# A change to a kernel

A Trainium2 kernel in raw Bass for eight cores. Each change is traced through the code before it is run; then its result is given, and at the end why.

## The inputs

From the reference program:

~~~python
D_MODEL = 1024
BATCH = 1
SEQ = 256
DEPTH = 2
N_A = DEPTH // 2
N_B = DEPTH - N_A
S5_GROUP = 16
S5_WIDTH = D_MODEL
S5_GROUPS = S5_WIDTH // S5_GROUP
S5_STATE = 64
HEAD_DIM = 64
N_HEADS = D_MODEL // HEAD_DIM
N_KV_HEADS = 4
Q_PER_KV = N_HEADS // N_KV_HEADS
WINDOW = 128
ATTN_BLOCK = 128
ROPE_THETA = 10000.0
PEER_HEADS = 8
PEER_KEY_DIM = 128
PEER_HALF = PEER_KEY_DIM // 2
PEER_N_KEYS = 128
PEER_N_EXPERTS = PEER_N_KEYS * PEER_N_KEYS
PEER_TOPK = 16
PEER_TOKEN_BLOCK = 128
N_COND = 6 * DEPTH + 4
RMS_EPS = 1e-6
NEG_INF = -1e30
kernel_name = "yoco_s5_swa_sink_peer_adaln"
_drawn_inputs = setup_inputs
def setup_inputs(seed: int = 0) -> dict:
    key = jax.random.key(seed)
    ks = jax.random.split(key, 32)
    f32 = jnp.float32
    B, S, D = BATCH, SEQ, D_MODEL
    def nrm(k, shape, s):
        return jax.random.normal(k, shape, f32) * s
    G, P, C = S5_GROUPS, S5_STATE, S5_GROUP
    n = jnp.arange(P, dtype=f32)
    return {
        "x": nrm(ks[0], (B, S, D), 1.0),
        "c": nrm(ks[1], (B, D), 1.0),
        "positions": jnp.broadcast_to(jnp.arange(S, dtype=jnp.int32)[None, :], (B, S)),
        "w_cond": nrm(ks[2], (D, N_COND * D), 0.5 * D ** -0.5),
        "b_cond": nrm(ks[3], (N_COND * D,), 0.02),
        "norm_mix": 1.0 + nrm(ks[4], (DEPTH, D), 0.02),
        "norm_ffn": 1.0 + nrm(ks[5], (DEPTH, D), 0.02),
        "s5_w_in": nrm(ks[6], (N_A, D, S5_WIDTH), D ** -0.5),
        "s5_a_re": -0.5 + nrm(ks[7], (N_A, G, P), 0.01),
        "s5_a_im": math.pi * n + nrm(ks[8], (N_A, G, P), 0.01),
        "s5_log_dt": jax.random.uniform(ks[9], (N_A, G), f32, math.log(1e-3), math.log(1e-1)),
        "s5_b_re": nrm(ks[10], (N_A, G, P, C), (2 * C) ** -0.5),
        "s5_b_im": nrm(ks[11], (N_A, G, P, C), (2 * C) ** -0.5),
        "s5_c_re": nrm(ks[12], (N_A, G, C, P), P ** -0.5),
        "s5_c_im": nrm(ks[13], (N_A, G, C, P), P ** -0.5),
        "s5_d": nrm(ks[14], (N_A, G, C), 1.0),
        "s5_w_glu": nrm(ks[15], (N_A, S5_WIDTH, S5_WIDTH), S5_WIDTH ** -0.5),
        "s5_b_glu": nrm(ks[16], (N_A, S5_WIDTH), 0.02),
        "s5_w_out": nrm(ks[17], (N_A, S5_WIDTH, D), S5_WIDTH ** -0.5),
        "kv_norm": 1.0 + nrm(ks[18], (D,), 0.02),
        "w_kv": nrm(ks[19], (D, 2 * N_KV_HEADS * HEAD_DIM), D ** -0.5),
        "attn_w_q": nrm(ks[20], (N_B, D, N_HEADS * HEAD_DIM), D ** -0.5),
        "attn_sinks": nrm(ks[21], (N_B, N_HEADS), 0.5),
        "attn_w_o": nrm(ks[22], (N_B, N_HEADS * HEAD_DIM, D), (N_HEADS * HEAD_DIM) ** -0.5),
        "peer_w_q": nrm(ks[23], (DEPTH, D, PEER_HEADS * PEER_KEY_DIM), D ** -0.5),
        "peer_sub_keys": nrm(ks[24], (DEPTH, PEER_HEADS, 2, PEER_N_KEYS, PEER_HALF), PEER_HALF ** -0.5),
        "peer_u": nrm(ks[25], (DEPTH, PEER_N_EXPERTS, D), D ** -0.5),
        "peer_v": nrm(ks[26], (DEPTH, PEER_N_EXPERTS, D), 1.0),
        "final_norm": 1.0 + nrm(ks[27], (D,), 0.02),
    }
def setup_inputs(seed=0):
    import zlib
    import numpy as np
    out = dict(_drawn_inputs(seed))
    spreads = {}
    factors = {'norm_mix': 3.529,
     's5_a_re': 22.349,
     's5_b_glu': 5.266,
     'kv_norm': 7.239,
     'attn_sinks': 64.0,
     'final_norm': 9.979}
    for name, (base, spread) in spreads.items():
        noise = np.random.default_rng([zlib.crc32(name.encode()), seed]).standard_normal(out[name].shape)
        drawn = base * np.exp(spread * noise) if base else spread * noise
        out[name] = jnp.asarray(drawn.astype(out[name].dtype))
    for name, factor in factors.items():
        out[name] = (out[name] * factor).astype(out[name].dtype)
    return out
~~~

## The kernel

This version passes the check below. Parts that the changes do not touch are left out, as marked.

~~~python
from contextlib import ExitStack
import concourse.bass as bass
from concourse import mybir
import numpy as np
F32 = mybir.dt.float32
I32 = mybir.dt.int32
U32 = mybir.dt.uint32
BF16 = mybir.dt.bfloat16
ALU = mybir.AluOpType
ACT = mybir.ActivationFunctionType
AX = mybir.AxisListType
CORES = 8
P = 128
D = 1024
KC = D // P
T = 256
OWN = T // CORES
HEADS = 8
TOPK = 16
PAIRS = 32
SLOTS = 4
# ... lines 22 to 26 left out
QUAD = P // OWN
SEEN = 5
# ... lines 29 to 34 left out
EXPERT_SLOTS = HEADS * TOPK // QUAD
# ... lines 36 to 40 left out
GATHERS = 13
ORDER = [(_k, _g, _s) for _g in range(SEEN + 1) for _k in "uv" for _s in range(EXPERT_SLOTS)]
GATHER_AT = {which: n for n, which in enumerate(ORDER)}
USED = {}
_count = {"dot": 0, "sum": 0}
for _k in "uv":
    for _g in range(SEEN + 1):
        for _s in range(EXPERT_SLOTS):
# ... lines 49 to 52 left out
CHAIN = [("attn_q", 8), ("w_kv", 4), ("w_o", 8), ("peer_q1", 8)]
CHAIN_AT = {"attn_q": 0, "w_kv": 8, "w_o": 12, "peer_q1": 20}
CHAIN_SLOTS = 8
CHAIN_PLACE = {}
for _name, _slots, _use in (("attn_q", range(8), 1), ("w_kv", range(4), 2), ("w_o", range(4, 8), 2)):
    for _m, _k in enumerate(_slots):
        CHAIN_PLACE[_name, _m] = (_k, _use)
LAST_OF_0 = 2 * SEEN * EXPERT_SLOTS - GATHERS
LATE_ROWS = [("w_o", _m) for _m in range(4, KC)] + [("peer_q1", _m) for _m in range(KC)]
LATE_PLACE = {_which: (LAST_OF_0 + _i) % GATHERS for _i, _which in enumerate(LATE_ROWS)}
COND_GROUPS = [(0, 1), (2, 3, 4), (5, 6, 7), (12, 13), (8, 9, 10), (11, 14, 15)]
PE_COLS = 16
FIRST_COLS = 16
EARLY_COLS = 43
OWN_COLS = 3
COND_SLOTS = OWN_COLS + 4
EARLY_WITH = [0] * 8 + [2, 0, 0, 5, 6, 2, 2, 2, 2, 2, 2] + [1] * 13
GLU_COLS, OUT_COLS, QUERY_COLS = (1, 1, 1, 1, 2, 2, 1, 1), (1, 1, 1, 1, 1, 1, 1, 1), (1, 2, 1, 2, 1, 1, 1, 1)
BEFORE_GLU, BEFORE_QUERY = 12, 3
# ... lines 72 to 77 stand in the diff
        COND_AT[_n] = len(COND_AT)
COND_FIRST = [sum(len(g) for g in COND_GROUPS[:k]) * KC for k in range(len(COND_GROUPS) + 1)]
AT = {_name: sum(_count for _, _count in STREAM[:_i]) for _i, (_name, _) in enumerate(STREAM)}
# ... lines 81 to 83 left out
        self.eng, self.sem, self.n = eng, sem, 0
# ... lines 85 to 87 left out
    def sync(self):
        self.eng.wait_ge(self.sem, self.n)
def build(nc, x_t, own_mask_d, c_col_d, c_row_d, b_cond, norms, ident_d, time_d, w_cond0, w_cond, w_in, w_glu, w_out,
          s5_lam, s5_b, s5_c, s5_d, b_glu, peer_wq0, keys_d, u_tab0, u_tab1, v_tab0, v_tab1,
          w_kv, attn_wq, w_o, peer_wq1, small_d, pos_d, out_t):
    ctx = ExitStack()
    with ctx:
        def sb(name, shape, dt=F32, c=ctx):
            return c.enter_context(nc.sbuf_tensor(name, shape, dt))
        def sem(name):
            return ctx.enter_context(nc.semaphore(name))
# ... lines 99 to 101 left out
        own_mask = sb("own_mask", [P, T])
        cond = sb("cond", [P, P])
        bcond = sb("bcond", [P, P])
        norm_sb = sb("norm_sb", [P, 6, KC])
        gs = sb("gs", [P, 6, KC])
        c_row = sb("c_row", [P, D])
        c_col = sb("c_col", [P, KC])
        cring = sb("cring", [P, OWN_COLS, D])
        eps_sb = sb("eps_sb", [P, 3])
# ... lines 111 to 116 stand in the diff
            n = 1
            for s in shape:
                n *= s
            v = big[:, at:at + n]
            if dt is not None:
                v = v.bitcast(dt)
            if len(shape) == 2:
                return v.rearrange("p (a b) -> p a b", a=shape[0])
            if len(shape) == 3:
                return v.rearrange("p (a b c) -> p a b c", a=shape[0], b=shape[1])
            if len(shape) == 4:
                return v.rearrange("p (a b c d) -> p a b c d", a=shape[0], b=shape[1], c=shape[2])
            return v
# ... lines 130 to 133 left out
        cond0 = [area(at, D) for at in (26624, 27648, 28672, 29696, 16384, 17408)]
# ... lines 135 to 137 left out
        b_wide = [area(at, 2, PAIRS, 32) for at in (14336, 12288)]
# ... lines 139 to 142 left out
        cond_rows = area(30720, 2, 512)
# ... lines 144 to 148 left out
        gathered = area(2560, GATHERS, D)
# ... lines 150 to 155 left out
        h_tok = area(20480, 2, D)
        spread = area(22528, 2, EXPERT_SLOTS, OWN)
        y_tok = area(24576, D)
# ... lines 159 to 170 left out
        id_f = area(r_at + 448, EXPERT_SLOTS)
        ids = area(r_at + 900, 3, EXPERT_SLOTS, dt=U32)
        gate = area(r_at + 740, 2, 2, TOPK)
        act_sum = area(r_at + 804, 2, EXPERT_SLOTS)
# ... lines 175 to 186 left out
        angle = area(32064, 5, 3, 32)
        rsin, rcos = angle[:, 3], angle[:, 4]
        h_kv = area(0, KC, P)
# ... lines 190 to 195 stand in the diff
        tt = sb("tt", [P, STEPS_N], c=s5_mem)
        sm = sb("sm", [P, 78, PAIRS], c=s5_mem)
        prod = sb("prod", [P, 2, 1024], c=s5_mem)
# ... lines 199 to 205 stand in the diff
        part = [prod[:, k].rearrange(half_of, c=2, a=PAIRS) for k in range(2)]
        by_cos, by_sin = (prod[:, k, 0:512].rearrange(half_of, c=4, a=2) for k in range(2))
        turned, state = wz[:, 0], wz[:, 1]
# ... lines 209 to 213 left out
        NORM_MEM = [([squares[:, 0], squares[:, 1]], norm0[:, 0], norm0[:, 1])] + \
            [([sq[:, 0:4], sq[:, 4:8]], std, rstd)] * 4
        late = ExitStack()
        cond_late = sb("cond_late", [P, COND_SLOTS - OWN_COLS, D], c=late)
        chain_late = sb("chain_late", [P, 4, D], c=late)
        late.close()
        cond_slot = [cring[:, k] for k in range(OWN_COLS)] + [cond_late[:, k] for k in range(COND_SLOTS - OWN_COLS)]
        chain_slot = [ring[:, k].rearrange("p a b -> p (a b)") for k in range(SLOTS)] + \
            [chain_late[:, k] for k in range(CHAIN_SLOTS - SLOTS)]
        sb("late_rest", [P, 8 * D])
        late = ExitStack()
        sb("below_scan_cols", [P, 128], c=late)
        scan_cols = sb("scan_cols", [P, 2, D], c=late)
        late.close()
        EARLY_AGAIN = 11
        act_gelu = sb("act_gelu", [P, 2, EXPERT_SLOTS])
        kT = sb("kT", [P, 4, KEYS_N])
        vN = sb("vN", [P, 2, 256])
        h_own = sb("h_own", [P, KC, OWN])
        q_own = sb("q_own", [P, KC, OWN])
# ... lines 234 to 241 stand in the diff
        upper = ctx.enter_context(nc.psum_tensor("upper", [P, 2, 512], F32))
        bank = [lower[:, 0], lower[:, 1], *(inner[:, q] for q in range(4)), upper[:, 0], upper[:, 1]]
        s_const = sem("s_const")
# ... lines 245 to 259 left out
        s_cdone = sem("s_cdone")
# ... lines 261 to 312 left out
        s_cond = [sem(f"s_cond{i}") for i in range(COND_SLOTS)]
        s_chain = [sem(f"s_chain{i}") for i in range(CHAIN_SLOTS)]
        s_late = sem("s_late")
        s_used = sem("s_used")
# ... lines 317 to 342 left out
        s_oev = sem("s_oev")
        s_hf = sem("s_hf")
        s_pqtok = sem("s_pqtok")
# ... lines 346 to 351 stand in the diff
            [(gathered[:, k], (s_pulse, KC)) for k in range(5)] + [(gathered[:, k], (s_y, KC)) for k in range(5, 9)] + \
            [(gathered[:, k], (s_cdone, 7)) for k in range(9, 11)]
        TOGETHER = 7
        s_early_first = sem("s_early_first")
        s_early = [s_early_first] * TOGETHER + [sem(f"s_early{i}") for i in range(TOGETHER, len(early_place))]
        SOURCE = {"w_in": w_in, "w_glu": w_glu, "w_out": w_out, "peer_q0": peer_wq0,
                  "w_kv": w_kv, "attn_q": attn_wq, "w_o": w_o, "peer_q1": peer_wq1}
        U_TAB, V_TAB = (u_tab0, u_tab1), (v_tab0, v_tab1)
        MIX0, FFN0, KVN, MIX1, FFN1, FINAL = range(6)
        SCALE = [1, 4, 13, 7, 10, 15]
        SHIFT = [0, 3, 12, 6, 9, 14]
        def vec(n, ch):
            return cond[:, COND_AT[n] * KC + ch:COND_AT[n] * KC + ch + 1]
        def done(name):
            return s_used, CHAIN_AT[name] + dict(CHAIN)[name]
        def summed(g):
            return s_vsum, USED["v", g, EXPERT_SLOTS - 1][1]
        def vec8(n, width):
            return cond[:, COND_AT[n] * KC:COND_AT[n] * KC + KC].unsqueeze(2).broadcast_to([P, KC, width])
        def window(g):
            a = T - OWN * (g % SEEN + 1)
# ... lines 373 to 384 stand in the diff
            sp.dma_start(lam[:], s5_lam).then_inc(s_lam, 16)
            sp.dma_start(c_col[:], c_col_d).then_inc(s_ccol, 16)
            sp.dma_start(xT[:], x_t).then_inc(s_const, 16)
            sp.dma_start(own_mask[:], own_mask_d).then_inc(s_const, 16)
            sp.dma_start(small, small_d).then_inc(s_small, 16)
            sp.dma_start(pos_i, pos_d).then_inc(s_small, 16)
            def load_first(i):
                if i >= len(cond0):
                    sp.wait_ge(s_cpe, i - len(cond0) + 1)
                sp.dma_start(cond0[i % len(cond0)], w_cond0[i]).then_inc(s_c0[i % len(cond0)], 16)
            for i in range(16):
                load_first(i)
            def load_block(n):
                if n >= SLOTS:
                    sp.wait_ge(s_plain, n - SLOTS + 1)
                name, m = BLOCKS[n]
                sp.dma_start(ring[:, n % SLOTS].rearrange("p a b -> p (a b)"), SOURCE[name][m])\
                    .then_inc(s_slot[n % SLOTS], 16)
            def load_early(i):
                k, use = early_at(i)
                if use > 1:
                    sp.wait_ge(s_cdone, i - EARLY_AGAIN + 1 + FIRST_COLS - PE_COLS)
                elif early_place[k][1]:
                    sp.wait_ge(*early_place[k][1])
                sp.dma_start(early_place[k][0], w_cond[i]).then_inc(s_early[k], 16)
# ... lines 410 to 414 left out
            for n in range(SLOTS, len(BLOCKS)):
                if n == AT["peer_q0"]:
                    sp.wait_ge(s_plain, AT["w_out"])
                    sp.dma_start(KEYS, keys_d[0]).then_inc(s_keys, 16)
                load_block(n)
                for _ in range(EARLY_WITH[n]):
                    load_early(early)
# ... lines 422 to 433 stand in the diff
                    sp.wait_ge(s_used, k + 1)
                sp.dma_start(chain_slot[k], SOURCE[name][m]).then_inc(s_chain[k], 16)
            def load_late(i):
                name, m = LATE_ROWS[i]
                by, count = USED[ORDER[LAST_OF_0 + i]]
                sp.wait_ge({"dot": s_dot, "sum": s_vsum}[by], count)
                sp.dma_start(gathered[:, LATE_PLACE[name, m]], SOURCE[name][m]).then_inc(s_late, 16)
            column = EARLY_COLS
            def load_columns(n):
                nonlocal column
                for _ in range(n):
                    load_column(column)
                    column += 1
# ... lines 447 to 449 left out
            sp.wait_ge(s_cdone, OWN_COLS + FIRST_COLS - PE_COLS)
            load_columns(OWN_COLS)
            for m in range(SLOTS):
                sp.wait_ge(s_plain, len(BLOCKS) - SLOTS + m + 1)
                load_chain("attn_q", m)
            sp.wait_ge(s_plain, len(BLOCKS))
            load_rows("attn_q", range(SLOTS, 8))
            load_columns(PHASE_COLS[1] - OWN_COLS)
            load_columns(PHASE_COLS[2])
            load_columns(PHASE_COLS[3])
            sp.wait_ge(s_sc, SEEN)
            sp.dma_start(KEYS, keys_d[1]).then_inc(s_keys, 16)
# ... lines 462 to 471 stand in the diff
        @block.gpsimd
        def _(pool):
# ... lines 474 to 477 left out
            nc.gpsimd.memset(c_pad[:], 0.0).then_inc(s_ones, 1)
            nc.gpsimd.memset(halves[:], 0.0).then_inc(s_ones, 1)
            pool.wait_ge(s_ones, 6)
            nc.gpsimd.memset(halves[0:64, 0:1], 1.0).then_inc(s_ones, 1)
            pool.wait_ge(s_ones, 7)
            nc.gpsimd.memset(halves[64:P, 1:2], 1.0).then_inc(s_ones, 1)
# ... lines 484 to 492 left out
            for n, (table, g, s) in enumerate(ORDER):
                if table == "u" and s % TOPK == 0:
                    pool.wait_ge(s_ids, 2 * g + s // TOPK + 1)
                if n >= GATHERS:
                    by, count = USED[ORDER[n - GATHERS]]
                    pool.wait_ge(used[by], count)
# ... lines 499 to 503 left out
        def _(act):
# ... lines 505 to 512 left out
            nc.scalar.activation(c_pad[:, :, 0], c_col[:], ACT.Silu).then_inc(s_silu, 1)
# ... lines 514 to 519 left out
            for dst, src in ((bcond[:], b_cond), (norm_sb[:], norms), (ident[:], ident_d)):
# ... lines 521 to 528 left out
            def root(k):
                act.wait_ge(s_ms, k + 1)
                width = T if k == 0 else KEYS_N
                nc.scalar.activation(NORM_MEM[k][1][:, 0:width], bank[6][:, 0:width], ACT.Sqrt, scale=1.0 / D,
# ... lines 533 to 538 left out
            def evacuate(m):
                act.wait_ge(s_plain, m + 1)
                nc.scalar.copy(uT[:, m].rearrange("p i k -> p k i"),
# ... lines 542 to 547 left out
            def into_out(i):
                for m in range(4):
                    act.wait_ge(s_into, 4 * i + m + 1)
                    nc.scalar.copy(into_state[:, i, 2 * m:2 * m + 2].rearrange("p a b c -> p (a b c)"), bank[m][:, :])\
                        .then_inc(s_intoev, 1)
            def row_out(n):
                act.wait_ge(s_cpe, 8 * n + 8)
                nc.scalar.copy(cond_rows[:, n], bank[4 + n][:, :]).then_inc(s_rows, 1)
            def c_out(k):
                act.wait_ge(s_cset, k)
                src = (c_part if k % 2 else part[0])
                for g in range(2):
                    rows = slice(64 * g, 64 * g + 64)
                    nc.scalar.copy(c_wide[rows, k, :, :, 16 * g:16 * g + 16], src[rows]).then_inc(s_cwide, 1)
            def decay_of(ch):
                if ch >= 2:
                    act.wait_ge(s_scan, ch - 1)
                nc.scalar.copy(decay[:, ch % 2, :, 1:STEPS_N],
# ... lines 566 to 568 left out
            for half in range(2):
                nc.scalar.activation(NORM_MEM[0][0][half], xT[:, half * 4:half * 4 + 4], ACT.Square)\
# ... lines 571 to 594 left out
            for g in range(2):
                rows = slice(64 * g, 64 * g + 64)
                nc.scalar.copy(c_wide[rows, 0, 0, :, 16 * g:16 * g + 16], c_in[rows, 0]).then_inc(s_cwide, 1)
# ... lines 598 to 612 left out
            for half in range(2):
                nc.scalar.copy(direct[:, 4 * half:4 * half + 4].rearrange("p a b c -> p (a b c)"), bank[6 + half][:, :])\
# ... lines 615 to 629 left out
            for m in range(8):
                act.wait_ge(s_plain, AT["peer_q0"] + m + 1)
                nc.scalar.copy(qT[:, m, SEE], bank[m % 2][:, 0:KEYS_N]).then_inc(s_q0, 1)
            def scores_out(g):
                act.wait_ge(*((s_hf, 1) if g == SEEN else (s_hfull, KC)))
                nc.scalar.copy(sq_part.rearrange("p a (q t) -> p a q t", q=QUAD),
                               hT[:, :, window(g)].unsqueeze(2).broadcast_to([P, KC, QUAD, OWN])).then_inc(s_hrep, 1)
                act.wait_ge(s_sc, g + 1)
                nc.scalar.copy(SC[g % 2].rearrange("p a b c -> p (a b c)"), bank[SCORE_BANK][:, :]).then_inc(s_scev, 1)
                act.wait_ge(s_ht, g + 1)
                if g >= 2:
                    act.wait_ge(s_dot, EXPERT_SLOTS * (g - 1))
                for half in range(2):
                    nc.scalar.copy(h_tok[:, g % 2, half * 512:half * 512 + 512], bank[TOK_BANKS[half]][:, :])\
# ... lines 644 to 647 left out
            def gelu_experts(g):
                act.wait_ge(s_dot, EXPERT_SLOTS * (g + 1))
                nc.scalar.activation(act_gelu[:, g % 2], act_sum[:, g % 2], ACT.Gelu_apprx_tanh).then_inc(s_egelu, 1)
            def tokens_out(n, banks, ready, count):
                act.wait_ge(ready, count)
                if n:
                    act.wait_ge(s_yt, n)
                for half in range(1 if n >= SEEN - 1 else 2):
                    nc.scalar.copy(y_tok[:, half * 512:half * 512 + 512], bank[banks[half]][:, :]).then_inc(s_ytok, 1)
            def part_norm(n, width):
                nc.scalar.activation(warm[:], eps_sb[:, 2:3], ACT.Sqrt)
                act.wait_ge(s_pms, n + 1)
                nc.scalar.activation(std_part[:, 0:width], bank[TURN_BANK][:, 0:width], ACT.Sqrt, scale=1.0 / D,
                                     bias=eps_sb[:, 2:3]).then_inc(s_pstd, 1)
            def values_out(part, width, ready, src):
                act.wait_ge(*ready)
                nc.scalar.copy(vN[0:width, part], bank[src][0:width, 256:512]).then_inc(s_vtok, 1)
            def keys_out(part, width):
# ... lines 666 to 671 stand in the diff
            for g in range(SEEN):
                if g == 3:
                    act.wait_ge(*done("attn_q"))
                    for half in range(2):
                        nc.scalar.copy(y_tok[:, half * 512:half * 512 + 512], bank[SUM_BANKS[half]][:, :]).then_inc(s_qparts, 1)
# ... lines 677 to 694 left out
                if g == 3:
                    act.wait_ge(s_qt, 1)
                    nc.scalar.copy(q_own[:].rearrange("p a t -> p (a t)"), bank[TURN_BANK][:, 0:KC * OWN])\
                        .then_inc(s_qtev, 1)
                if g < SEEN - 1:
                    tokens_out(g, SUM_BANKS, *summed(g))
            tokens_out(SEEN - 1, SUM_BANKS, *summed(SEEN - 1))
            part_norm(2, OWN)
            act.wait_ge(*done("w_kv"))
            nc.scalar.copy(y_tok[:, 0:512], bank[KV_BANK][:, :]).then_inc(s_kvparts, 1)
# ... lines 705 to 710 left out
            nc.scalar.activation(esink, esink, ACT.Exp).then_inc(s_p, 1)
            act.wait_ge(s_pt, 1)
            nc.scalar.copy(pT[0].rearrange("p a b -> p (a b)"), bank[0][:, :]).then_inc(s_ptev, 1)
# ... lines 714 to 726 stand in the diff
        @block.vector
        def _(dve):
            v = nc.vector
            st = Steps(dve, s_dve)
            def do(ins):
                st.add(ins)
                st.sync()
            def cond_column(col, blk):
                v.scalar_tensor_tensor(blk, blk, 1.0, c_row[:], ALU.mult, ALU.mult, accum_out=cond[:, col:col + 1])\
                    .then_inc(s_cdone, 1)
            early = 0
            def early_columns(n):
                nonlocal early
                for _ in range(n):
                    k, use = early_at(early)
                    dve.wait_ge(s_early[k], 16 * TOGETHER if k < TOGETHER else 16 * use)
                    cond_column(early + FIRST_COLS, early_place[k][0])
                    early += 1
            def cond_bias(group):
                dve.wait_ge(s_cdone, COND_FIRST[group + 1] - PE_COLS)
                cols = slice(COND_FIRST[group], COND_FIRST[group + 1])
                do(v.tensor_tensor(cond[:, cols], cond[:, cols], bcond[:, cols], ALU.add))
            def scales(which):
                at = COND_AT[SCALE[which]] * KC
                st.add(v.scalar_tensor_tensor(gs[:, which], cond[:, at:at + KC], 1.0, norm_sb[:, which], ALU.add, ALU.mult))
            def inverse_root(k):
                _, root_k, rstd_k = NORM_MEM[k]
# ... lines 754 to 941 left out
            dve.wait_ge(s_cdone, 24 - PE_COLS)
# ... lines 943 to 946 left out
            dve.wait_ge(s_cdone, 40 - PE_COLS)
# ... lines 948 to 998 left out
            def dots(g, meanwhile=None):
                dve.wait_ge(s_htok, 2 * g + 2)
                for s in range(EXPERT_SLOTS):
                    n = GATHER_AT["u", g, s]
                    k = n % GATHERS
                    dve.wait_ge(s_got[k], 16 * (n // GATHERS + 1))
                    count = USED["u", g, s][1]
                    if count > 2:
                        dve.wait_ge(s_dot, count - 2)
                    v.scalar_tensor_tensor(dump[count % 2], gathered[:, k], 1.0, h_tok[:, g % 2], ALU.mult, ALU.mult,
                                           accum_out=act_sum[:, g % 2, s:s + 1]).then_inc(s_dot, 1)
                    if meanwhile is not None:
                        meanwhile(s)
# ... lines 1012 to 1018 left out
            def half_out(n, banks, ready, count):
                dve.wait_ge(ready, count)
                dve.wait_ge(s_yt, n)
                v.tensor_copy(y_tok[:, 512:1024], bank[banks[1]][:, :]).then_inc(s_ytok, 1)
            def x_update(n, toks, which):
                dve.wait_ge(s_yt, n + 1)
                do(v.tensor_tensor(x_add, bank[TURN_BANK][:, 0:KC * OWN].rearrange("p (a t) -> p a t", a=KC),
                                   vec8(which, OWN), ALU.mult))
                v.tensor_tensor(xT[:, :, toks], xT[:, :, toks], x_add, ALU.add).then_inc(s_xup, 1)
            def late_column(i):
                slot, arrived, count = late_place(i)
                dve.wait_ge(arrived, count)
                cond_column(i + FIRST_COLS, slot)
# ... lines 1032 to 1036 left out
            def part_root(n, toks, width):
                dve.wait_ge(s_pstd, n + 1)
                do(v.reciprocal(rstd_part[:, 0:width], std_part[:, 0:width]))
                do(v.tensor_tensor(sq_part[:, :, 0:width], xT[:, :, toks],
                                   rstd_part[:, 0:width].unsqueeze(1).broadcast_to([P, KC, width]), ALU.mult))
# ... lines 1042 to 1069 left out
            column = EARLY_COLS
            def late_columns(n):
                nonlocal column
                for _ in range(n):
                    late_column(column)
                    column += 1
# ... lines 1076 to 1088 left out
            def queries_turned():
                dve.wait_ge(s_qown, 1)
                dve.wait_ge(s_rtrig, 2)
                for half in range(2):
                    if half:
                        dve.wait_ge(s_qrot, 2)
                    rotated(bank[TOK_BANKS[half]][0:OWN, :], 8, OWN, 2,
                            [(q_tok[0:OWN, half * 512:half * 512 + 512].rearrange("p (a b) -> p a b", a=8), s_qrot)])
# ... lines 1097 to 1112 left out
            for g in range(SEEN):
                dots(g, beside(g))
# ... lines 1115 to 1118 left out
                if g + 1 < SEEN:
                    route(g + 1)
                    late_columns(PHASE_COLS[g])
                if g == 0:
                    dve.wait_ge(s_cdone, 48 - PE_COLS)
                    do(v.tensor_tensor(cond[:, 40:48], cond[:, 40:48], bcond[:, 40:48], ALU.add))
                if g == 1:
                    dve.wait_ge(s_cdone, 64 - PE_COLS)
                    do(v.tensor_tensor(cond[:, 48:64], cond[:, 48:64], bcond[:, 48:64], ALU.add))
                    scales(MIX1)
                    st.sync()
                if g == 2:
                    part_root(0, window(SEEN), OWN)
                    part_modulate(MIX1, h_own[:], OWN, s_hq)
                if g == 3:
                    cond_bias(3)
# ... lines 1135 to 1149 stand in the diff
                st.add(v.scalar_tensor_tensor(
                    probs[:, 2 * half:2 * half + 2], bank[6 + half][:, 0:2 * KEYS_N].rearrange("p (a b) -> p a b", a=2),
                    0.125, masks.unsqueeze(1).broadcast_to([P, 2, KEYS_N]), ALU.mult, ALU.add))
# ... lines 1153 to 1157 left out
            v.tensor_tensor(esink, sinks, rowm, ALU.subtract).then_inc(s_sm, 1)
            dve.wait_ge(s_p, 5)
            do(v.tensor_tensor(rsum, rsum, esink, ALU.add))
# ... lines 1161 to 1188 stand in the diff
            x_update(SEEN + 1, window(SEEN), 11)
            part_squares(window(SEEN), OWN, SEEN + 2)
            part_root(4, window(SEEN), OWN)
            part_modulate(FINAL, h_own[:], OWN, s_final)
        @block.tensor
        def _(pe):
            mm = nc.tensor.matmul
            def arrived(name, m):
                n = AT[name] + m
                pe.wait_ge(s_slot[n % 4], 16 * (n // 4 + 1))
            def product(name, m, src, chunk):
                arrived(name, m)
                for kc in range(KC):
                    if m == 0:
                        pe.wait_ge(chunk, kc + 1)
                    last = mm(bank[m % 2][:, 0:KEYS_N], ring[:, (AT[name] + m) % 4, kc], src[:, kc],
                              start=kc == 0, stop=kc == KC - 1)
                last.then_inc(s_plain, 1)
            def sum_squares(k, ch):
# ... lines 1208 to 1210 left out
                last = mm(bank[6][:, 0:width], ones[:], src[:, 0:width], start=ch == 0, stop=ch == KC - 1)
# ... lines 1212 to 1215 left out
            def first_block(i):
                n, kc = i // KC, i % KC
                pe.wait_ge(s_c0[i % len(cond0)], 16 * (i // len(cond0) + 1))
                for half in range(2):
                    at = 32 * (kc % 2 + 2 * half)
                    last = mm(bank[4 + n][at:at + 32, :], c_pad[:, kc], cond0[i % len(cond0)][:, half * 512:half * 512 + 512],
                              start=kc < 2, stop=kc >= KC - 2)
                last.then_inc(s_cpe, 1)
            def first_vector(n):
                pe.wait_ge(s_rows, n + 1)
                for c in range(4):
                    last = mm(bank[7][:, n * KC + c:n * KC + c + 5:4], cond_rows[:, n, c * P:c * P + P], halves[:],
# ... lines 1228 to 1257 left out
            def w_in_product(m):
                arrived("w_in", m)
                if m >= 2:
                    pe.wait_ge(s_evac, m - 1)
                for kc in range(KC):
                    if m == 0:
                        pe.wait_ge(s_h, kc + 1)
                    last = mm(bank[m % 2][:, 0:T], ring[:, m % 4, kc], h0[:, kc], start=kc == 0, stop=kc == KC - 1)
                last.then_inc(s_plain, 1)
            def pulses(ch):
# ... lines 1268 to 1270 left out
                for c in range(2):
                    for i in range(STEP):
                        for q in range(4):
                            rows = slice(32 * q, 32 * q + 32)
                            last = mm(bank[2 + q][:, c * STEPS_N:c * STEPS_N + STEPS_N], into_state[rows, i, ch, c],
                                      uT[rows, ch, i], start=i == 0, stop=i == STEP - 1)
                last.then_inc(s_pulse, 1)
            def direct_kernels():
                pe.wait_ge(s_cwide, 4 + 2 * STEP)
                for ch in range(KC):
                    at = (ch % 4) * P
                    for c in range(2):
                        for q in range(4):
                            rows = slice(32 * q, 32 * q + 32)
                            last = mm(bank[6 + ch // 4][rows, at:at + P], b_wide[1][:, c, 4 * ch + q],
                                      c_wide[:, 0:STEP, c, 4 * ch + q], start=c == 0, stop=c == 1)
                last.then_inc(s_direct, 1)
            def outputs(ch):
# ... lines 1289 to 1294 left out
                for s in range(STEP):
                    cols = slice(s * OUT_N, s * OUT_N + OUT_N)
                    for c in range(2):
                        for q in range(4):
                            mm(out[32 * q:32 * q + 32, cols], c_wide[:, s + 1, c, 4 * ch + q], seen_state[ch % 2][:, c, q],
# ... lines 1300 to 1335 left out
            def head_scores(g, h):
# ... lines 1337 to 1341 left out
                return mm(bank[SCORE_BANK][OWN * q:OWN * q + OWN, (h % 2) * 2 * P:(h % 2) * 2 * P + 2 * P],
# ... lines 1343 to 1349 left out
            def scores(g):
# ... lines 1351 to 1358 left out
                for ch in range(KC):
                    last = mm(bank[TOK_BANKS[ch // 4]][:, (ch % 4) * P:(ch % 4) * P + P],
                              sq_part[:, ch], ident[:], start=True, stop=True)
                last.then_inc(s_ht, 1)
            def expert_sum(g, meanwhile=None):
# ... lines 1364 to 1366 left out
                for s in range(EXPERT_SLOTS):
# ... lines 1368 to 1371 left out
                    for half in range(2):
                        done = mm(bank[SUM_BANKS[half]][part, :], spread[:, g % 2, s],
                                  gathered[:, k, half * 512:half * 512 + 512],
                                  start=s < QUAD, stop=s >= EXPERT_SLOTS - QUAD)
                    done.then_inc(s_vsum, 1)
# ... lines 1377 to 1383 left out
            def turn_parts(src, dst, last_signal):
                for ch in range(KC):
                    last = mm(dst[:, ch * OWN:ch * OWN + OWN], src[:, ch * P:ch * P + P], select, start=True, stop=True)
                last.then_inc(last_signal, 1)
            def turn_sum(n):
# ... lines 1389 to 1393 left out
                turn_parts(y_tok, bank[TURN_BANK], s_yt)
            def part_squares(n, width):
                pe.wait_ge(s_psq, n + 1)
                mm(bank[TURN_BANK][:, 0:width], ones[:], sq_sum[:, 0:width], start=True, stop=True).then_inc(s_pms, 1)
            def chain_rows(name, m):
                k, use = CHAIN_PLACE[name, m]
                pe.wait_ge(s_chain[k], 16 * use)
                return chain_slot[k]
            def keys_values(part, width):
                pe.wait_ge(s_hkv, part + 1)
                for m in range(4):
                    rows = chain_rows("w_kv", m)
                    for i in range(2):
                        last = mm(bank[KV_BANK][0:width, :], h_kv[:, 2 * m + i, 0:width], rows[:, i * 512:i * 512 + 512],
                                  start=m == 0 and i == 0, stop=m == 3 and i == 1)
                last.then_inc(s_kv, 1)
            def own_keys_values():
                pe.wait_ge(s_hkv, 2)
                for m in range(4):
                    rows = chain_rows("w_kv", m)
                    for i in range(2):
                        n = 2 * m + i
                        at = OWN * (n % QUAD)
                        last = mm(bank[KV_BANK][at:at + OWN, :], h_kv[:, n, 0:OWN], rows[:, i * 512:i * 512 + 512],
                                  start=n < QUAD, stop=n >= KC - QUAD)
                    last.then_inc(s_used, 1)
                pe.wait_ge(s_kvparts, 1)
                mm(bank[KT_BANK][0:OWN, :], select, y_tok[:, 0:512], start=True, stop=True).then_inc(s_kvown, 1)
# ... lines 1422 to 1429 left out
            def group_of(n, half):
                at = OWN * ((n + 2 * half) % QUAD)
                return slice(at, at + OWN)
            def own_parts(name, lhs, banks):
                for m in range(KC):
                    if (name, m) in LATE_PLACE:
                        pe.wait_ge(s_late, 16 * len(LATE_ROWS))
                        rows = gathered[:, LATE_PLACE[name, m]]
                    else:
                        rows = chain_rows(name, m)
                    for half in range(2):
# ... lines 1441 to 1446 stand in the diff
            def beside(g):
                def meanwhile(s):
                    if s == 2 and g + 2 < SEEN:
# ... lines 1450 to 1453 left out
                    if s == 16 and g == 3:
                        pe.wait_ge(s_qrot, 4)
                        pe.wait_ge(s_xup, 3)
                        turn(q_tok, bank[TURN_BANK], s_qt)
                return meanwhile
            for g in range(SEEN):
                expert_sum(g, beside(g))
                turn_sum(g)
                if g == 2:
                    pe.wait_ge(s_hq, 1)
                    own_parts("attn_q", h_own, SUM_BANKS)
                    pe.wait_ge(s_qparts, 2)
                    pe.wait_ge(s_htok, 2 * SEEN)
                    for half in range(2):
                        last = mm(bank[TOK_BANKS[half]][0:OWN, :], select, y_tok[:, half * 512:half * 512 + 512],
# ... lines 1469 to 1480 left out
            for kv in range(4):
                for r in range(2):
                    rows = slice(64 * r, 64 * r + 64)
                    last = mm(bank[SUM_BANKS[kv // 2]][rows, (kv % 2) * KEYS_N:(kv % 2) * KEYS_N + KEYS_N],
# ... lines 1485 to 1490 stand in the diff
                nc.tensor.transpose(bank[0][:, kv * P:kv * P + P], probs[:, kv, 0:P], ident[:])
                last = nc.tensor.transpose(bank[1][0:OWN, kv * P:kv * P + P], probs[:, kv, P:KEYS_N], ident[:])
            last.then_inc(s_pt, 1)
            pe.wait_ge(s_ptev, 2)
            for kv in range(4):
                for r in range(2):
                    out = bank[SCORE_BANK][64 * r:64 * r + 64, kv * 64:kv * 64 + 64]
                    cols = slice(64 * r, 64 * r + 64)
                    mm(out, vN[:, 0, kv * 64:kv * 64 + 64], pT[0][:, kv, cols], start=True, stop=False)
# ... lines 1500 to 1515 stand in the diff
_INS = ["x_t", "own_mask_d", "c_col_d", "c_row_d", "b_cond", "norms", "ident_d", "time_d", "w_cond0", "w_cond", "w_in",
        "w_glu", "w_out", "s5_lam", "s5_b", "s5_c", "s5_d", "b_glu", "peer_wq0", "keys_d", "u_tab0", "u_tab1", "v_tab0",
        "v_tab1", "w_kv", "attn_wq", "w_o", "peer_wq1", "small_d", "pos_d"]
def lay_out_core(core, x, positions, attn_sinks):
    f = np.float32
    n = OWN * (core + 1)
    x_win = np.zeros((T, D), f)
# ... lines 1523 to 1537 left out
    by_row = attn_sinks[0].reshape(4, 2, 2).transpose(2, 1, 0).reshape(4, 4)
# ... lines 1539 to 1544 left out
    return {
        "x_t": np.ascontiguousarray(x_win.T.reshape(KC, P, T).transpose(1, 0, 2)),
        "own_mask_d": np.ascontiguousarray(np.broadcast_to((np.arange(T) >= T - n).astype(f), (P, T))),
# ... lines 1548 to 1550 left out
def lay_out(c, w_cond, b_cond, norm_mix, norm_ffn, s5_w_in, s5_a_re, s5_a_im, s5_log_dt,
            s5_b_re, s5_b_im, s5_c_re, s5_c_im, s5_d, s5_w_glu, s5_b_glu, s5_w_out, kv_norm, w_kv, attn_w_q,
            attn_w_o, peer_w_q, peer_sub_keys, peer_u, peer_v, final_norm):
    f = np.float32
    def blocks(w):
        n = w.shape[-1] // P
        return np.ascontiguousarray(w.reshape(KC, P, n, P).transpose(2, 1, 0, 3)).reshape(n, P, D)
    def cols(v):
        return np.ascontiguousarray(v.reshape(-1, P).T)
    def pair(a):
        return a.reshape(PAIRS, 2, 64).transpose(1, 2, 0).reshape(P, PAIRS)
    def by_state(a):
        return a.reshape(PAIRS, 2, 64, 16).transpose(1, 2, 0, 3).reshape(P, PAIRS, 16)
    keys = np.zeros((2, 2, 64, HEADS, 2, P), f)
    for half in range(2):
        keys[:, half, :, :, half, :] = peer_sub_keys[:, :, half].transpose(0, 3, 1, 2)
    order = list(COND_AT)
    cond_rows = w_cond.T.reshape(16, KC, P, D)[order].reshape(P, P, D)
    log_dt = np.broadcast_to(s5_log_dt[0][:, None], (64, 64))
    return {
        "c_col_d": cols(c[0]),
        "c_row_d": np.ascontiguousarray(np.broadcast_to(c[0], (P, D))),
        "b_cond": np.ascontiguousarray(cols(b_cond).reshape(P, 16, KC)[:, order].reshape(P, P)),
        "norms": np.ascontiguousarray(np.stack([cols(v) for v in (norm_mix[0], norm_ffn[0], kv_norm, norm_mix[1],
# ... lines 1575 to 1582 stand in the diff
        "s5_c": np.ascontiguousarray(np.stack([by_state(s5_c_re[0].transpose(0, 2, 1)),
                                               by_state(s5_c_im[0].transpose(0, 2, 1))], axis=1)),
        "s5_d": cols(s5_d[0].reshape(-1)), "b_glu": cols(s5_b_glu[0]),
        "peer_wq0": blocks(peer_w_q[0]), "peer_wq1": np.ascontiguousarray(peer_w_q[1].reshape(KC, P, D)),
        "keys_d": keys.reshape(2, P, HEADS, 2 * P),
        "u_tab0": np.ascontiguousarray(peer_u[0]), "u_tab1": np.ascontiguousarray(peer_u[1]),
        "v_tab0": np.ascontiguousarray(peer_v[0]), "v_tab1": np.ascontiguousarray(peer_v[1]),
        "w_kv": np.ascontiguousarray(w_kv.reshape(4, 2, P, 512).transpose(0, 2, 1, 3)).reshape(4, P, D),
        "attn_wq": np.ascontiguousarray(attn_w_q[0].reshape(KC, P, D)),
        "w_o": np.ascontiguousarray(attn_w_o[0].reshape(KC, P, D)),
    }
def kernel(**inputs):
# ... lines 1595 to 1606 left out
    got = [r.results[core]["out_t"].transpose(2, 1, 0).reshape(OWN, D) for core in range(CORES)]
    return np.concatenate(got).reshape(1, T, D)
~~~

## The check

Each version is built for the chip and then run in the instruction-level simulator with its race detector on. The run must end, and the outputs must be finite and agree with the reference within bounds. A version can fail by a data race, a semaphore race, a deadlock, NaN or inf, wrong values, a read of memory that it has not written, or a refusal by the build. The simulator fills memory that was never written with NaN and refuses most reads of bytes that still belong to an earlier tile. The race detector takes semaphore waits and drains, with what follows from them, as order. Queue order serves between TensorE's matmuls and transposes, except in the row-tile case below; on another engine it does not order a compute instruction's write after an earlier compute instruction's read, whatever the distance. It also counts as data races, when nothing orders them, two engines on one PSUM bank and 32-partition quadrant, reads included; two matmuls from different row tiles of one tiling mode into one bank and quadrant; and two Pool instructions in which different Q7 cores both read or both write the same 16 partitions, the cores being counted from each operand's start partition. A wait on an engine's compute instruction covers its earlier compute instructions. Most reads of SBUF or PSUM bytes last written under another tensor's name are refused, padding included.

## Change 1, to the kernel above

~~~diff
--- before.py
+++ after.py
@@ -72,6 +72,8 @@
 assert sum(GLU_COLS + OUT_COLS + QUERY_COLS) + BEFORE_GLU + BEFORE_QUERY == EARLY_COLS
 assert sum(EARLY_WITH) == EARLY_COLS - OWN_COLS - 2
 PHASE_COLS = (0, 5, 8, 8, 4)
+LAST_ROWS = 3 * KC
+LAST_BANK = (4, 0, 1)
 COND_AT = {}
 for _group in COND_GROUPS:
     for _n in _group:
@@ -111,6 +113,7 @@
         bglu = sb("bglu", [P, KC])
         warm = sb("warm", [P, 1])
         halves = sb("halves", [P, 2])
+        c_pad = sb("c_pad", [P, KC, 32])
         big = sb("big", [P, 32768])
         ring = sb("ring", [P, SLOTS, KC, P])
         def area(at, *shape, dt=None):
@@ -190,6 +193,7 @@
         k_rot = area(1024, 4, 2, 64)
         rope_t = area(1536, 2, 512)
         q_tok = area(0, D)
+        last_rows = area(1024, 3, 512)
         s5_mem = ExitStack()
         lam = sb("lam", [P, 3, PAIRS], c=s5_mem)
         dcol = sb("dcol", [P, KC], c=s5_mem)
@@ -199,7 +203,6 @@
         wz = sb("wz", [P, 2, 2, 256], c=s5_mem)
         out_mem = sb("out_mem", [P, 4, 320], c=s5_mem)
         decay = sb("decay", [P, 2, 4, STEPS_N], c=s5_mem)
-        c_pad = sb("c_pad", [P, KC, 32], c=s5_mem)
         norm0 = sb("norm0", [P, 2, T], c=s5_mem)
         s5_mem.close()
         half_of = "p (c a b) -> p c a b"
@@ -234,8 +237,7 @@
         probs = sb("probs", [P, 4, KEYS_N])
         pT = [sb("pT_before", [P, 4, P])[:], area(15872, 4, P)]
         dump = [pT[0].rearrange("p a b -> p (a b)").bitcast(BF16), pT[1].rearrange("p a b -> p (a b)").bitcast(BF16)]
-        std_part = sb("std_part", [P, P])
-        rstd_part = sb("rstd_part", [P, P])
+        std_part, rstd_part = own_mask[:, 0:P], own_mask[:, P:2 * P]
         rowm, nrowm, rsum, esink = (area(32008 + 4 * k, 4) for k in range(4))
         lower = ctx.enter_context(nc.psum_tensor("lower", [P, 2, 512], F32))
         inner = ctx.enter_context(nc.psum_tensor("inner", [P, 4, 512], F32))
@@ -346,6 +348,9 @@
         s_pqt = sem("s_pqt")
         s_pqev = sem("s_pqev")
         s_final = sem("s_final")
+        s_lpe = sem("s_lpe")
+        s_lrow = sem("s_lrow")
+        s_lvec = sem("s_lvec")
         s_out = sem("s_out")
         early_place = [(cring[:, k], None) for k in range(OWN_COLS)] + [(scan_cols[:, k], None) for k in range(2)] + \
             [(area(at, D), (s_direct, 1)) for at in (12288, 13312)] + \
@@ -373,12 +378,17 @@
             return slice(a, a + OWN)
         KEY_BANKS = (1, 2)
         KV_BANK, KT_BANK, SCORE_BANK, TURN_BANK, TOK_BANKS, SUM_BANKS = 0, 1, 2, 3, (4, 5), (6, 7)
+        COLUMNS_N = P - FIRST_COLS - LAST_ROWS
         def late_place(i):
-            j = i - (P - FIRST_COLS - CHAIN_SLOTS)
-            if j >= 0:
-                return chain_slot[j], s_chain[j], 16 * 3
             k = (i - EARLY_COLS) % COND_SLOTS
             return cond_slot[k], s_cond[k], 16 * ((i - EARLY_COLS) // COND_SLOTS + 1)
+        def last_place(n):
+            if n < COND_SLOTS:
+                return late_place(COLUMNS_N + n)
+            if n < COND_SLOTS + CHAIN_SLOTS:
+                k = n - COND_SLOTS
+                return chain_slot[k], s_chain[k], 16 * 3
+            return late_place(COLUMNS_N + n - CHAIN_SLOTS)
         block = ctx.enter_context(nc.Block())
         @block.sync
         def _(sp):
@@ -422,12 +432,19 @@
                     early += 1
             def load_column(i):
                 slot, arrived, _ = late_place(i)
-                if i >= P - FIRST_COLS - CHAIN_SLOTS:
-                    j = i - (P - FIRST_COLS - CHAIN_SLOTS)
-                    sp.wait_ge(s_used, CHAIN_AT["w_kv"] + j + 1 if j < 4 else CHAIN_AT["w_o"] + j - 4 + 1)
-                elif i - EARLY_COLS >= COND_SLOTS:
+                if i - EARLY_COLS >= COND_SLOTS:
                     sp.wait_ge(s_cdone, i - COND_SLOTS + 1 + FIRST_COLS - PE_COLS)
                 sp.dma_start(slot, w_cond[i]).then_inc(arrived, 16)
+            def load_last(n):
+                slot, arrived, _ = last_place(n)
+                j = n - COND_SLOTS
+                if j < 0:
+                    sp.wait_ge(s_cdone, COLUMNS_N + j + 1 + FIRST_COLS - PE_COLS)
+                elif j < CHAIN_SLOTS:
+                    sp.wait_ge(s_used, CHAIN_AT["w_kv"] + j + 1 if j < 4 else CHAIN_AT["w_o"] + j - 4 + 1)
+                else:
+                    sp.wait_ge(s_lpe, j - CHAIN_SLOTS + 1)
+                sp.dma_start(slot, w_cond0[PE_COLS + n]).then_inc(arrived, 16)
             def load_chain(name, m):
                 k, _ = CHAIN_PLACE[name, m]
                 if name != "attn_q":
@@ -462,10 +479,13 @@
             load_rows("w_kv", range(4))
             load_columns(PHASE_COLS[4])
             load_rows("w_o", range(4))
-            load_columns(12)
+            load_columns(COLUMNS_N - column)
+            for n in range(COND_SLOTS):
+                load_last(n)
             for i in range(len(LATE_ROWS)):
                 load_late(i)
-            load_columns(32)
+            for n in range(COND_SLOTS, LAST_ROWS):
+                load_last(n)
             sp.wait_ge(s_final, 1)
             sp.dma_start(out_t, h_own[:]).then_inc(s_out, 16)
             sp.wait_ge(s_out, 16)
@@ -666,6 +686,9 @@
                 act.wait_ge(s_kt, part + 1)
                 nc.scalar.copy(kT[:, :, part * P:part * P + width],
                                bank[KEY_BANKS[part]][:, 0:4 * width].rearrange("p (a b) -> p a b", a=4)).then_inc(s_ktev, 1)
+            def last_row_out(n):
+                act.wait_ge(s_lpe, KC * n + KC)
+                nc.scalar.copy(last_rows[:, n], bank[LAST_BANK[n]][:, :]).then_inc(s_lrow, 1)
             scores_out(0)
             exp_gates(0)
             scores_out(1)
@@ -714,13 +737,16 @@
             nc.scalar.copy(pT[1][0:OWN].rearrange("p a b -> p (a b)"), bank[1][0:OWN, :]).then_inc(s_ptev, 1)
             act.wait_ge(s_o, 1)
             nc.scalar.copy(h_own[:], bank[2][:, 0:KC * OWN].rearrange("p (a t) -> p a t", a=KC)).then_inc(s_oev, 1)
-            tokens_out(SEEN, TOK_BANKS, *done("w_o"))
+            tokens_out(SEEN, SUM_BANKS, *done("w_o"))
             part_norm(3, OWN)
+            last_row_out(0)
             act.wait_ge(*done("peer_q1"))
             for half in range(2):
                 nc.scalar.copy(q_tok[:, half * 512:half * 512 + 512], bank[half][:, :]).then_inc(s_pqtok, 1)
             scores_out(SEEN)
             exp_gates(SEEN)
+            last_row_out(1)
+            last_row_out(2)
             gelu_experts(SEEN)
             tokens_out(SEEN + 1, SUM_BANKS, *summed(SEEN))
             part_norm(4, OWN)
@@ -1135,15 +1161,16 @@
                     scales(KVN)
                     st.sync()
             late_columns(PHASE_COLS[SEEN - 1])
-            late_columns(3)
-            late_columns(3)
+            late_columns(COLUMNS_N - column)
+            cond_bias(4)
+            scales(FFN1)
+            st.sync()
             half_out(SEEN - 1, SUM_BANKS, *summed(SEEN - 1))
             x_update(SEEN - 1, window(SEEN - 1), 5)
             part_squares(window(SEEN - 1), OWN, SEEN)
             part_root(2, window(SEEN - 1), OWN)
             dve.wait_ge(s_kv, 1)
             part_modulate(KVN, h_kv[:, :, 0:OWN], OWN, s_hkv)
-            late_columns(6)
             keys_turned(1, OWN, (s_kvown, 1), KT_BANK)
             for half in range(2):
                 dve.wait_ge(s_s, half + 1)
@@ -1161,28 +1188,20 @@
             do(v.reciprocal(rsum, rsum))
             v.tensor_tensor(probs[:], probs[:], rsum.unsqueeze(2).broadcast_to([P, 4, KEYS_N]), ALU.mult)\
                 .then_inc(s_pn, 1)
-            late_columns(5)
-            late_columns(3)
-            cond_bias(4)
-            scales(FFN1)
-            st.sync()
-            late_columns(5)
-            half_out(SEEN, TOK_BANKS, *done("w_o"))
+            half_out(SEEN, SUM_BANKS, *done("w_o"))
             x_update(SEEN, window(SEEN), 8)
             part_squares(window(SEEN), OWN, SEEN + 1)
             part_root(3, window(SEEN), OWN)
             part_modulate(FFN1, hT[:, :, window(SEEN)], OWN, s_hf)
-            late_columns(4)
             dve.wait_ge(s_pqt, 1)
             v.tensor_copy(qT[:, :, window(SEEN)], bank[TURN_BANK][:, 0:KC * OWN].rearrange("p (a t) -> p a t", a=KC))\
                 .then_inc(s_pqev, 1)
-            late_columns(1)
             route(SEEN)
-            dots(SEEN, lambda s: late_columns(s % 4 // 3 if s >= 16 else 0))
+            dots(SEEN)
             weigh(SEEN)
-            for a in range(0, EXPERT_SLOTS, 8):
-                late_columns((2, 3, 3, 2)[a // 8])
-            cond_bias(5)
+            dve.wait_ge(s_lvec, 3)
+            do(v.tensor_tensor(cond[:, P - LAST_ROWS:P], bank[TURN_BANK][:, 256:256 + LAST_ROWS], bcond[:, P - LAST_ROWS:P],
+                               ALU.add))
             scales(FINAL)
             st.sync()
             half_out(SEEN + 1, SUM_BANKS, *summed(SEEN))
@@ -1441,6 +1460,25 @@
                         last = mm(bank[banks[half]][group_of(m, half), :], lhs[:, m], rows[:, half * 512:half * 512 + 512],
                                   start=m < QUAD, stop=m >= KC - QUAD)
                     last.then_inc(s_used, 1)
+            last_n = 0
+            def last_blocks(count):
+                nonlocal last_n
+                for _ in range(count):
+                    slot, arrived, uses = last_place(last_n)
+                    pe.wait_ge(arrived, uses)
+                    kc = last_n % KC
+                    for half in range(2):
+                        at = 32 * (kc % 2 + 2 * half)
+                        done = mm(bank[LAST_BANK[last_n // KC]][at:at + 32, :], c_pad[:, kc], slot[:, half * 512:half * 512 + 512],
+                                  start=kc < 2, stop=kc >= KC - 2)
+                    done.then_inc(s_lpe, 1)
+                    last_n += 1
+            def last_vector(n):
+                pe.wait_ge(s_lrow, n + 1)
+                for c in range(4):
+                    done = mm(bank[TURN_BANK][:, 256 + n * KC + c:256 + n * KC + c + 5:4], last_rows[:, n, c * P:c * P + P],
+                              halves[:], start=True, stop=True)
+                done.then_inc(s_lvec, 1)
             pe.wait_ge(s_hfull, KC)
             scores(0)
             scores(1)
@@ -1485,6 +1523,7 @@
                               q_own[rows, 2 * kv:2 * kv + 2], kT[rows, kv], start=True, stop=True)
                 if kv % 2:
                     last.then_inc(s_s, 1)
+            last_blocks(5)
             pe.wait_ge(s_pn, 1)
             pe.wait_ge(s_vtok, 2)
             for kv in range(4):
@@ -1500,16 +1539,22 @@
                     last = mm(out, vN[0:OWN, 1, kv * 64:kv * 64 + 64], pT[1][0:OWN, kv, cols], start=False, stop=True)
             last.then_inc(s_o, 1)
             pe.wait_ge(s_oev, 1)
-            own_parts("w_o", h_own, TOK_BANKS)
+            own_parts("w_o", h_own, SUM_BANKS)
             turn_sum(SEEN)
+            last_blocks(1)
             part_squares(3, OWN)
+            last_blocks(2)
             pe.wait_ge(s_hf, 1)
             own_parts("peer_q1", hT[:, :, window(SEEN)], (0, 1))
             pe.wait_ge(s_pqtok, 2)
             turn_parts(q_tok, bank[TURN_BANK], s_pqt)
             pe.wait_ge(s_pqev, 1)
             pe.wait_ge(s_keys, 32)
+            pe.wait_ge(s_lrow, 1)
             scores(SEEN)
+            last_blocks(LAST_ROWS - KC)
+            for n in range(3):
+                last_vector(n)
             expert_sum(SEEN)
             turn_sum(SEEN + 1)
             part_squares(4, OWN)
@@ -1575,8 +1620,8 @@
                                                                  norm_ffn[1], final_norm)], axis=1)),
         "ident_d": np.eye(P, dtype=f),
         "time_d": np.ascontiguousarray(np.broadcast_to(np.arange(STEPS_N, dtype=f), (P, STEPS_N))),
-        "w_cond0": np.ascontiguousarray(w_cond.reshape(KC, P, 16, D)[:, :, 0:2].transpose(2, 0, 1, 3)).reshape(16, P, D),
-        "w_cond": np.ascontiguousarray(cond_rows[FIRST_COLS:]),
+        "w_cond0": np.ascontiguousarray(w_cond.reshape(KC, P, 16, D)[:, :, [0, 1, 11, 14, 15]].transpose(2, 0, 1, 3)).reshape(40, P, D),
+        "w_cond": np.ascontiguousarray(cond_rows[FIRST_COLS:P - LAST_ROWS]),
         "w_in": blocks(s5_w_in[0]), "w_glu": blocks(s5_w_glu[0]), "w_out": blocks(s5_w_out[0]),
         "s5_lam": np.ascontiguousarray(np.stack([pair(s5_a_re[0]), pair(s5_a_im[0]), pair(log_dt)], axis=1)),
         "s5_b": np.ascontiguousarray(np.stack([by_state(s5_b_re[0]), by_state(s5_b_im[0])], axis=1)),
~~~

### Trace

1. The hunks in order.
 - Constants: `LAST_ROWS = 3 * KC` = 24, `LAST_BANK = (4, 0, 1)`.
 - `c_pad` moves from `s5_mem` to the main stack.
 - `last_rows` is a new area at 1024, 3 x 512.
 - `std_part` and `rstd_part` become halves of `own_mask`.
 - New semaphores `s_lpe`, `s_lrow`, `s_lvec`.
 - `late_place` loses its chain branch; `last_place` maps 24 weight rows to `cond_slot` and `chain_slot`.
 - SP: `load_last`, and a new load order.
 - ACT: `last_row_out`; w_o is taken from `SUM_BANKS`.
 - DVE: late columns end earlier; the last 24 cond columns come from `TURN_BANK` 256:280.
 - PE: `last_blocks`, `last_vector`, w_o into `SUM_BANKS`, a wait on `s_lrow`.
 - Host: `w_cond0` has 40 blocks, `w_cond` 88.

2. Column counts. `COLUMNS_N` = 128 - 16 - 24 = 88. `EARLY_COLS` 43 plus `PHASE_COLS` 25 gives 68, so `load_columns(COLUMNS_N - column)` loads 20, and DVE likewise. The last is i = 87, cond column 103. `COND_FIRST[5]` = 13*8 = 104 = `P - LAST_ROWS`. `cond_bias(4)` waits `s_cdone` for 104 - 16 = 88, which 88 columns supply. The groups then left are (11, 14, 15), matching `[0, 1, 11, 14, 15]` and the index `PE_COLS + n` = 16..39. Counts agree.

3. Space and `c_pad`. `c_pad` is 8*32 = 256 floats; the two removed tensors were 128 each, so the main stack is unchanged. `norm0` moves down by 256 floats inside `s5_mem`; it was the last tensor there. `c_pad` is written by the Pool memset and by ACT's Silu under its own name, and no longer lies under `cond_late` or `chain_late`, so the late PE reads find its data.

4. Does `own_mask` still have readers when ACT writes `std_part`? Its readers lie in left-out lines. The first `part_norm` comes in the expert loop, after the state-space part. No printed line shows a conflict, and the name of the tensor is the same.

5. `last_rows` covers 1024..2560: `k_rot` 1024..1536 and `rope_t` 1536..2560, below `gathered` at 2560. `last_row_out(0)` follows `tokens_out(SEEN, ...)`, which waits on w_o; w_o follows `s_oev`, hence the attention and the rotated keys. `q_tok` ends at 1024. The region is free then.

6. PE arithmetic in `last_blocks`. For kc = 0, half 0: rows 0:32; kc = 1: rows 32:64; half 1: rows 64:96 and 96:128. `start=kc < 2` opens each quadrant once, `stop` closes at kc 6 and 7. The Trainium skill's PSUM page says groups in different quadrants of one bank are independent, so none clears another's bits. `last_vector` sums rows 0:64 into column c and 64:128 into c + 4; for n = 2, c = 3 the slice 275:280:4 names 275 and 279. Each is one closed matmul.

7. Banks. Bank 4 is filled by n = 0..7 in pieces 5, 1, 2. Its earlier users, the `h_tok` turns and the query rows, are covered by PE's `s_htok` and `s_qrot` waits. w_o now goes to banks 6 and 7, whose score reads precede `s_pn`. `scores(SEEN)` overwrites bank 4 after `pe.wait_ge(s_lrow, 1)`. Banks 0 and 1 are reused after `s_pqtok` reaches 2. `TURN_BANK` is written by `last_vector` after `s_pqev`; DVE's read of it precedes `half_out(SEEN + 1, ...)`. These close.

8. First trips of `load_last`. n = 0: `late_place(88)`, k = 45 % 7 = 3, use 45//7 + 1 = 7; the wait is `s_cdone` for 88 - 7 + 1 = 82, which is column i = 81, the slot's previous holder. n = 6: k = 51 % 7 = 2, wait 88. Middle: n = 7..14 take chain slots 0..7 with `s_used` 9..12 and 13..16, and `16 * 3` is the third use after attn_q and then w_kv or w_o. These are right.

9. Last trips. For n >= 15 the place is `late_place(COLUMNS_N + n - CHAIN_SLOTS)`, that is i = 80 + n:
 - n = 15: i = 95, k = 52 % 7 = 3, awaited count 16*8, wait `s_lpe` >= 1, so row 0 has left slot 3.
 - n = 21: i = 101, k = 58 % 7 = 2, wait `s_lpe` >= 7, row 6 has left.
 - n = 22: i = 102, k = 59 % 7 = 3, awaited count 16*9, wait `s_lpe` >= 22 - 7 - 8 + 1 = 8.
 - n = 23: k = 4, wait `s_lpe` >= 9.

 Is the wait for n = 22 enough? Slot 3 now belongs to row 15, not row 0. Rows are consumed in order, so row 15 is finished only at `s_lpe` 16. The remainder after 7 + 8 rows is 9, two more than `COND_SLOTS`.

10. Does some other line hold n = 22 back? SP's only wait in front of it is `sp.wait_ge(s_lpe, j - CHAIN_SLOTS + 1)`, with value 8. That value is reached by `last_blocks(2)` after `part_squares(3, OWN)`. PE reads row 15 much later, in `last_blocks(LAST_ROWS - KC)`, after peer_q1 and `scores(SEEN)`. SP never waits on `s_cond[3]`, so row 15's DMA completion is not ordered before row 22's DMA either. The Trainium skill's DMA page says two DMAs on one queue are not ordered and only the completion semaphore orders them. So row 22's DMA writes `cond_slot[3]`, with neither row 15's write nor PE's read of it ordered against it. Row 23 reaches slot 4 after `s_lpe` 9, while row 16 there needs 17: the same fault.

11. The companion effect. Both DMAs add 16 to `s_cond[3]`, and PE's wait for 128 stands open while the increments toward 144 may arrive, so that wait is ambiguous too. It comes after the conflicting write on the slot. The values for block row 15 (kc 7 of vector 14) would be wrong as well, later still.

12. Can a hang come first? SP passes `load_late` on gather counts, PE's `last_blocks(5)` needs only rows 0..4, loaded before that, and row 7 needs `s_used` 9. n = 22 needs only rows 0..7 consumed. Nothing waits in a circle on the printed lines.

13. Weighing: the banks, counts and sums close; the slot ring of seven is walked by nine final rows under waits that look back to the first seven only. The unordered overwrite exists on every schedule and comes before the ambiguous wait and the wrong sums. The forecast is a data race on `cond_slot[3]` between row 22's DMA and row 15's load and read.

Verdict before the run: it fails with a data race (chance of passing: 4 in 100).

### Result

The version failed with a data race.

~~~text
RaceCondition: Single-core race (core 0)
WRITE(cond_late) without proper synchronization with prior op WRITE(cond_late) that updates s_cond3 to 128, but this WRITE only waited on s_cond3 >= 112. Both are SDMA packets (numbered per (queue, engine) ring, over the whole run, in the order their producers registered them): prior is packets on HWDGE queue of SP (qSPDynamicHW) engines 0,1,2,3,4,5,6,7,8,9,10,11,12,13,14,15 (#187 on engine 0); current is packets on HWDGE queue of SP (qSPDynamicHW) engines 0,1,2,3,4,5,6,7,8,9,10,11,12,13,14,15 (#194 on engine 0): same ring (engine 0), but no packet from #187 up to (not including) #194 carries  [cut]
Prior Instruction I-397 :  SP DMACopy wait:S[s_lpe]>=1 out=[dt.float32@cond_late_set:[[4096, 128], [1, 1024]]] in=[dt.float32@w_cond0_set+4063232:[[1024, 128], [1, 1024]]] queue=qSPDynamicHW mode=Copy oob_is_err=True cce_op=AluOpType.bypass single_packet=False ant_dge_precooked=True  update:S[s_cond3]+=16
Current Instruction I-411 :  SP DMACopy wait:S[s_lpe]>=8 out=[dt.float32@cond_late_set:[[4096, 128], [1, 1024]]] in=[dt.float32@w_cond0_set+4980736:[[1024, 128], [1, 1024]]] queue=qSPDynamicHW mode=Copy oob_is_err=True cce_op=AluOpType.bypass single_packet=False ant_dge_precooked=True  update:S[s_cond3]+=16
~~~

## Trying a fix

Step 9 found this fault. I-397 is row 15's load after `s_lpe` 1, taking `s_cond3` to 128; I-411 is row 22's after `s_lpe` 8. Row 23 has the same slip. At 8 and 9 rows 7 and 8 have freed `chain_slot[0]` and `chain_slot[1]`, so `last_place` should wrap there.

~~~diff
--- before.py
+++ after.py
@@ -386,7 +386,7 @@
             if n < COND_SLOTS:
                 return late_place(COLUMNS_N + n)
-            if n < COND_SLOTS + CHAIN_SLOTS:
-                k = n - COND_SLOTS
-                return chain_slot[k], s_chain[k], 16 * 3
+            turn, k = divmod(n - COND_SLOTS, COND_SLOTS + CHAIN_SLOTS)
+            if k < CHAIN_SLOTS:
+                return chain_slot[k], s_chain[k], 16 * (3 + turn)
             return late_place(COLUMNS_N + n - CHAIN_SLOTS)
         block = ctx.enter_context(nc.Block())
~~~

All 15 slots now form one ring. Rows 22 and 23 use the fourth fill of chain slots 0 and 1, awaited at 64, and the existing waits for `s_lpe` 8 and 9 follow the reads of rows 7 and 8 and their waits for 48. Rows 15 to 21 keep slots freed by rows 0 to 6. No space is added and no wait circle is seen. The remaining risk is a hidden fault in left-out lines, such as early `own_mask` readers. Chance of passing: 83 in 100.

The patched version passed the check.

The pass bears out that, under waits for `s_lpe` 8 and 9, rows 22 and 23 must go to the slots that those counts have freed; it was not run on a chip. The patch cures the fault: SP's waits stay as they were, PE awaits rows 22 and 23 on `s_chain[0]` and `s_chain[1]` instead, and nothing of the change is given up. `s_chain[0]` and `s_chain[1]` gain a fourth fill, ordered after PE's waits for 48. The pass also clears the forecast's doubt about `own_mask` readers, as far as the check reaches. No other printed place shows the slip.

## Why change 1 failed

A load into a reused slot that a compute engine reads, as PE does here, must be ordered after that engine's read of the slot's latest holder. For the two writes in the message the Trainium skill's DMA page gives the reason: one queue does not order the writes of two DMAs, and only the completion semaphore does. PE's read waits for that semaphore and `s_lpe` counts the reads.

Before the change, each `cond_slot` load of `load_column` after the first seven waited for `s_cdone` of the column just before it in that slot, and the last eight columns took one chain slot each, so no ring was re-entered. A chip would likely give wrong values: PE would multiply row 15's chunk of `c_pad` with row 22's weights (inferred, not run).

The trace in hindsight. Steps 9 and 10 decided it. The message shows two writes; PE's read of row 15 and the pair of rows 16 and 23 are not in it. Step 10 is loose in "SP's only wait in front of it": earlier SP waits exist, such as those of rows 15 to 21, for `s_lpe` 1 to 7, none of them stronger. The ambiguous count in step 11 is a second effect of the same reuse; in the patched version no load follows row 15 on `s_cond[3]`. The pass also settles step 4, which rested on left-out `own_mask` readers, and bears out steps 7 and 12 on banks and hangs, as far as the check reaches.

To carry over. When loads revisit a ring of buffers after an excursion into other slots, compute the awaited count for every lap, the last included: it must cover the last read of the previous holder of that slot, not only that of an earlier lap's holder. Either the count or the choice of slot can be changed to make this so.
